# A change to a kernel

A Trainium2 kernel in raw Bass. Each change is traced through the code before it is run; then its result is given, and at the end why.

## The inputs

From the reference program:

~~~python
D_MODEL = 1024
BATCH = 1
SEQ = 256
DEPTH = 1
N_META = 16
BLK = 128
META_BLK = BLK
MLA_HEADS = 6
MLA_Q_RANK = 256
MLA_KV_RANK = 128
MLA_NOPE = 64
MLA_ROPE = 32
MLA_V = 64
ROPE_THETA = 10000.0
DIFF_HEADS = 4
DIFF_QK = 32
DIFF_V = 2 * DIFF_QK
SWA_HEADS = 6
SWA_KV_HEADS = 2
SWA_HD = 64
WINDOW = 128
REL_BUCKETS = 32
REL_MAX_DIST = 128
N_BIAS_HEADS = DIFF_HEADS + SWA_HEADS
D_FF = -(-(8 * D_MODEL) // (3 * 256)) * 256
NEG_INF = -1e30
IN_WIDTHS = (MLA_Q_RANK, MLA_KV_RANK, MLA_ROPE,
             DIFF_HEADS * 2 * DIFF_QK, DIFF_HEADS * 2 * DIFF_QK, DIFF_HEADS * DIFF_V,
             SWA_HEADS * SWA_HD, SWA_KV_HEADS * SWA_HD, SWA_KV_HEADS * SWA_HD)
D_IN = sum(IN_WIDTHS)
IN_OFFSETS = tuple(sum(IN_WIDTHS[:i + 1]) for i in range(len(IN_WIDTHS) - 1))
D_MIX = MLA_HEADS * MLA_V + DIFF_HEADS * DIFF_V + SWA_HEADS * SWA_HD
DN_HEADS = 8
DN_HEAD_DIM = 128
DN_W = DN_HEADS * DN_HEAD_DIM
DN_CONV = 4
DN_CHUNK = 64
NSA_HEADS = 16
NSA_GROUPS = 4
def setup_inputs(seed=0):
    out = dict(first_inputs(seed))
    for name, value in second_inputs(seed + 1).items():
        if name != "x":
            out[name + "_2"] = value
    return out
def setup_inputs(seed=0):
    import zlib
    import numpy as np
    out = dict(_drawn_inputs(seed))
    spreads = {}
    factors = {'attn_norm': 3.239,
     'mla_q_norm': 8.0,
     'mla_kv_norm': 8.0,
     'diff_lambda': 4.817,
     'diff_subln': 5.139,
     'swa_sinks': 22.869,
     'ffn_norm': 3.308,
     'norm_mix_2': 4.436,
     'dn_out_norm_2': 8.0,
     'nsa_q_norm_2': 8.0,
     'nsa_k_norm_cmp_2': 200.0,
     'nsa_k_norm_slc_2': 81.737,
     'nsa_k_norm_win_2': 92.607,
     'cmp_pos_k_2': 8.0,
     'cmp_pos_v_2': 29.24,
     'norm_mlp_2': 12.533}
    for name, (base, spread) in spreads.items():
        noise = np.random.default_rng([zlib.crc32(name.encode()), seed]).standard_normal(out[name].shape)
        drawn = base * np.exp(spread * noise) if base else spread * noise
        out[name] = __import__('jax').numpy.asarray(drawn.astype(out[name].dtype))
    for name, factor in factors.items():
        out[name] = (out[name] * factor).astype(out[name].dtype)
    return out
~~~

## The kernel

This version passes the check below. Parts that the changes do not touch are left out, as marked.

~~~python
import math
from contextlib import ExitStack
import numpy as np
import concourse.bass as bass
from concourse import mybir
F32 = mybir.dt.float32
I32 = mybir.dt.int32
F32R = mybir.dt.float32r
ALU = mybir.AluOpType
ACT = mybir.ActivationFunctionType
AXX = mybir.AxisListType.X
P = 128
D = 1024
KD = D // P
SEQ = 256
TT = SEQ // P
# ... lines 17 to 20 left out
MH, MQR, MKR, NOPE, ROPE, MV = 6, 256, 128, 64, 32, 64
DH, DQK, DV = 4, 32, 64
SH, SG, SD, WIN = 6, 2, 64, 128
BUCKETS, BH = 32, 10
# ... lines 25 to 29 left out
NSH, NSG, ND = 16, 4, 64
CL, CS, NC = 32, 16, 15
# ... lines 32 to 62 left out
for _n in FEATURES1:
    WIDTHS["in1_" + _n] = PIECE
# ... lines 65 to 68 left out
for _f in range(FT1):
    WIDTHS[f"gate.{_f}"] = WIDTHS[f"up1.{_f}"] = PIECE
    if _f % 4 == 3 or _f == FT1 - 1:
# ... lines 72 to 78 stand in the diff
    for _f in range(4 * _n, 4 * _n + 4):
        WIDTHS[f"up2.{_f}"] = PIECE
    if _n >= 1:
        for _f in range(4 * _n - 4, 4 * _n):
            WIDTHS[f"down2.{_f}"] = PIECE
for _f in range(28, 32):
# ... lines 85 to 91 stand in the diff
TURN = {n: sum((m in BY_POOL) == (n in BY_POOL) for m in PARTED[:i + 1]) for i, n in enumerate(PARTED)}
STARTS = {}
_at = 0
for _n, _w in WIDTHS.items():
    STARTS[_n] = _at
    _at += P * _w
TOTAL = _at
def build(nc, consts, params, weights, x, meta, out, line_dram):
    ctx = ExitStack()
    with ctx:
        def sb(name, shape, dt=F32):
            return ctx.enter_context(nc.sbuf_tensor(name, shape, dt))
        sems = {}
        def sem(name):
            if name not in sems:
                sems[name] = ctx.enter_context(nc.semaphore(name))
            return sems[name]
# ... lines 109 to 113 left out
        X = sb("X", [P, TT, D])
        hT = sb("hT", [P, 2, KD, ALL], F32R)
        ones = sb("ones", [P, P])
        st = sb("st", [P, 192])
        ARENA = 25472
        with nc.sbuf_tensor("arena", [P, ARENA], F32) as arena:
# ... lines 120 to 130 left out
        def par(name, rows=P):
            a, w = PARAM[name]
            return pbuf[0:rows, a:a + w]
        ident = cbuf[:, 0:P]
# ... lines 135 to 157 left out
        nsa = lay(0, [("PT", 2 * 4 * SEQ), ("Q", TT * D), ("qT", KD * SEQ), ("ksw", TT * 512), ("KT", 4 * SEQ),
# ... lines 159 to 177 left out
        def bank_of(name):
            return psum[:, jobs[name][0], :]
        job_piece = {}
        keep_ahead = {}
        def full(eng, name):
            if eng in keep_ahead:
                keep_ahead[eng](job_piece[name] + AHEAD)
            b, n = jobs[name]
            eng.wait_ge(bank_full[b], n + 1)
        def freed(eng, name):
            if eng in keep_ahead:
                keep_ahead[eng](job_piece[name] + AHEAD)
            b, n = jobs[name]
            eng.wait_ge(bank_free[b], n + 1)
        def release(ins, name):
            ins.then_inc(bank_free[jobs[name][0]], 1)
        counts = {}
        def signal(ins, name, by=1):
            ins.then_inc(sem(name), by)
            counts[name] = counts.get(name, 0) + by
            return counts[name]
        piece_used = {}
# ... lines 200 to 226 left out
        def groups_two():
            got = []
            for qt in range(TT):
                for g in range(NSG):
                    hs = list(range(4 * g, 4 * g + 4))
                    got.append(dict(kind="cmp", qt=qt, hs=hs, keys=NC, meta=NC, tiles=0, name=f"cmp{qt}_{g}"))
                    for kind in ("slc", "win"):
                        got.append(dict(kind=kind, qt=qt, hs=hs, keys=P * (qt + 1), meta=0, tiles=qt + 1,
# ... lines 235 to 243 stand in the diff
                n_maps = 0
            g["maps"] = [(h, c) for h in g["hs"] for c in range(2)] if g["kind"] == "dif" else [(h, 0) for h in g["hs"]]
            g["first"] = n_maps
            n_maps += len(g["maps"])
            g["last"] = n_maps
            g["per"] = 1 if g["kind"] == "dif" else min(len(g["maps"]), 512 // g["keys"])
        for G in (G1, G2):
            for i, g in enumerate(G):
# ... lines 252 to 264 left out
        def heads_qk(g, h, c):
# ... lines 266 to 281 left out
            slot = {"slc": 0, "win": 2}[g["kind"]] + (h // 4) % 2
# ... lines 283 to 293 left out
        def slabs(g):
            own, width = (att1, ALL) if g["kind"] in ("mla", "dif", "swa") else (nsa, SEQ)
            par_ = g["i"] % 2
            S = own["S"].rearrange("p (b m n) -> p b m n", b=2, m=4)[:, par_]
            PT = own["PT"].rearrange("p (b m n) -> p b m n", b=2, m=4)[:, par_]
# ... lines 299 to 302 left out
        gl = sb("gl", [P, TT, NH2])
        gcb = sb("gcb", [P, 64])
        hid = sb("hid", [P, 2, 60])
        kcT = sb("kcT", [P, 2, 16])
        vc = sb("vc", [16, 256])
        be = sig[:, 0:16].rearrange("p (t h) -> p t h", t=TT)
        sums = sb("sums", [P, 96])
        peaks = sb("peaks", [P, 96])
        npeaks = sb("npeaks", [P, 96])
# ... lines 312 to 317 stand in the diff
            return 2 * n if g["kind"] == "dif" else n
        def last_turn(g):
            per = 512 // (P * g["tiles"]) if g["tiles"] else 0
            return f"tt_{g['name']}_{(len(g['hs']) - 1) // per}" if per else f"tm_{g['name']}"
        block = ctx.enter_context(nc.Block())
        @block.tensor
        def _(pe):
            mm = nc.tensor.matmul
            taken = [0]
            def opened(name, bank=None):
                if bank is None:
                    bank = turn[0] % turn[1]
                    turn[0] += 1
                if used[bank]:
                    pe.wait_ge(bank_free[bank], used[bank])
                jobs[name] = (bank, used[bank])
                used[bank] += 1
                return psum[:, bank, :]
            def closed(ins, name):
                ins.then_inc(bank_full[jobs[name][0]], 1)
                job_piece[name] = taken[0]
            def whole(name):
                taken[0] = INDEX[name.split(".")[0] + ".0"]
                return loaded(pe, name)
            def split(name):
                taken[0] = INDEX[name] + 1
                pe.wait_ge(sem("split_pool" if name in BY_POOL else "split_vector"), TURN[name])
                return split_slot(name)
# ... lines 346 to 395 left out
            def turned(g):
# ... lines 397 to 409 left out
                per = 512 // (P * g["tiles"]) if g["tiles"] else 0
# ... lines 411 to 420 left out
            def weighted(g):
# ... lines 422 to 426 left out
                if g["tiles"]:
                    per = 512 // (P * g["tiles"])
# ... lines 429 to 560 left out
            def two_tokens(uname, tag, acts=hT):
                token_products(uname, [(f"{tag}_{t}", tiles2[t]) for t in range(TT)], acts)
            w = [half.rearrange("p (k n) -> p k n", k=KD) for half in split("small.0")]
            for t in range(TT):
                ps = opened(f"small_{t}")
                for k in range(KD):
                    last = three(ps[:, 0:64], [hT[:, s, k, tiles2[t]] for s in range(2)], [h[:, k, :] for h in w],
# ... lines 568 to 577 stand in the diff
                    piece = f"{uname}.{2 * n + j}"
                    last = feature_product(piece, tok, ps[:, SEQ * j:SEQ * j + SEQ])
                    if j == 0:
# ... lines 581 to 595 stand in the diff
                name = f"nqT_{k}"
                ps = opened(name)
# ... lines 598 to 603 stand in the diff
                name = f"nkT_{b}"
                ps = opened(name)
                for s in range(2):
                    for t in range(TT):
                        src = ksw[:, t, 256 * b + P * s:256 * b + P * s + P]
# ... lines 609 to 638 stand in the diff
            freed(pe, "nkT_0")
            freed(pe, "nkT_1")
# ... lines 641 to 652 stand in the diff
                for t in range(TT):
                    for q in range(2):
                        name = f"{tag}_{t}_{q}"
                        ps = opened(name)
                        for n in range(GH):
                            last = nc.tensor.transpose(ps[:, P * n:P * n + P], cv[:, w, GH * q + n, P * t:P * t + P], ident)
                        closed(last, name)
# ... lines 660 to 665 left out
            for t in range(TT):
                mm(ps[:, 8 * t:8 * t + 8], cst("upper"), gl[:, t, :], start=True, stop=True)
            closed(mm(ps[:, 16:24], ones[:, :], gl[:, 0, :], start=True, stop=True), "gc")
            pairs = [(t, q) for t in range(TT) for q in range(2)]
            for t, q in pairs:
                name = f"gr_{t}_{q}"
                ps = opened(name)
                for n in range(GH):
                    last = mm(ps[:, P * n:P * n + P], gl[:, t, GH * q + n:GH * q + n + 1].to_broadcast([P, P]),
                              cst("upper"), start=True, stop=True)
# ... lines 676 to 681 stand in the diff
                ps = opened(name)
                for j in range(2):
                    for t in range(TT):
                        at = SEQ * j + P * t
                        last = nc.tensor.transpose(ps[:, at:at + P], Kt[:, t, 2 * n + j, :], ident)
                closed(last, name)
            for n in range(4):
                freed(pe, f"knT_{n}")
            for t, q in pairs:
                for what in ("qk", "kk", "br"):
                    name = f"{what}_{t}_{q}"
                    ps = opened(name)
                    for n in range(GH):
                        h = GH * q + n
                        c = slice(P * t, P * t + P)
                        if what == "br":
                            last = mm(ps[:, P * n:P * n + P], be[:, t, h:h + 1].to_broadcast([P, P]), ident,
                                      start=True, stop=True)
                        else:
                            rhs = cv[:, 2, h, c] if what == "qk" else KnT[:, h, c]
                            last = mm(ps[:, P * n:P * n + P], KnT[:, h, c], rhs, start=True, stop=True)
                    closed(last, name)
            Xi = dn["Xi"].rearrange("p (g n) -> p g n", g=4)
# ... lines 705 to 710 stand in the diff
                pe.wait_ge(sem("y_new"), g + 1)
                for n in range(GH):
                    last = nc.tensor.transpose(ps[:, P * n:P * n + P], Yi[:, g, P * n:P * n + P], ident)
                closed(last, name)
            for lv in range(1, LEVELS):
                for g in range(4):
                    name = f"m{lv}_{g}"
                    ps = opened(name)
# ... lines 719 to 805 left out
        def _(sp):
# ... lines 807 to 809 left out
            for i, name in enumerate(PIECES):
                if i >= RAW:
# ... lines 812 to 814 left out
                    else:
                        sp.wait_ge(sem("split_pool" if before in BY_POOL else "split_vector"), TURN[before])
                w = WIDTHS[name]
                src = weights[STARTS[name]:STARTS[name] + P * w].rearrange("(p n) -> p n", p=P)
                sp.dma_start(raw[:, i % RAW, 0:w], src).then_inc(sem(f"piece_in{i % RAW}"), 16)
# ... lines 820 to 825 left out
        def _(act):
            A = nc.scalar.activation
            act.dma_start(cbuf[:, :], consts[:, 0:NCHELD]).then_inc(sem("const_in"), 16)
            act.dma_start(att1["causal"], consts[:, NCHELD:NEARLY]).then_inc(sem("const_in"), 16)
            act.dma_start(att1["S"][:, 0:NLATE - NEARLY], consts[:, NEARLY:NLATE]).then_inc(sem("const_in"), 16)
# ... lines 831 to 844 left out
            def turned_out(name_of, dst, width, gain=lambda k: None, parted=True):
                for k in range(KD):
                    name = name_of(k)
                    full(act, name)
                    g = gain(k)
                    src = bank_of(name)[:, 0:width]
                    out_ = dst[:, 0, k, 0:width] if parted else dst[:, k, 0:width]
                    ins = A(out_, src, ACT.Copy) if g is None else A(out_, src, ACT.Copy, scale=g)
                    if parted:
                        signal(ins, "turned_first")
                    else:
                        release(ins, name)
            def norm_sums(tag, base, junk):
                for t in range(TT):
                    signal(square_sums(X[:, t, :], base + t, junk[:, t, :]), tag)
# ... lines 860 to 867 stand in the diff
                if g["kind"] == "swa":
                    c0, c1 = g["first"], g["last"]
                    act.wait_ge(sem("sink_in"), g["swas"])
                    signal(A(difsum[:, c0:c1], difsum[:, c0:c1], ACT.Exp), "sink_exp")
            def probs_out(g):
                S, E, PT, PTm = slabs(g)
                G = G1 if g["kind"] in ("mla", "dif", "swa") else G2
                nm = len(g["hs"])
# ... lines 876 to 881 left out
                if g["tiles"]:
                    per = 512 // (P * g["tiles"])
# ... lines 884 to 919 left out
            act.dma_start(sz0[:, :, 0:META], shifted(DH, SH, 0, P, META)).then_inc(sem("bias_in"), 16)
            act.dma_start(sz0[:, :, META:144], shifted(DH, SH, 1, P + META, P)).then_inc(sem("bias_in"), 16)
            act.dma_start(sz1[:, :, 0:META], shifted(DH, SH, 0, 0, META)).then_inc(sem("bias_in"), 16)
            act.dma_start(sz1[:, :, META:ALL], shifted(DH, SH, 1, META, SEQ)).then_inc(sem("bias_in"), 16)
# ... lines 924 to 955 left out
            qT = one["qT"].rearrange("p (h n) -> p h n", h=MH)
# ... lines 957 to 988 left out
            turned_out(lambda k: f"norm3_{k}", hT, SEQ, lambda k: par("norm_mix")[:, k:k + 1])
            first_parts(job_piece["small_1"] + AHEAD)
            act.wait_ge(sem("small_in"), 1)
            signal(A(sig[:, :], sig[:, :], ACT.Exp, scale=-1.0), "small_exp")
            signal(A(soft[:, 16:32], soft[:, 16:32], ACT.Exp, scale=-1.0), "small_exp")
            signal(A(soft[:, 48:56], par("a_log"), ACT.Exp), "small_exp")
            act.wait_ge(sem("small_exp"), 3)
            signal(A(soft[:, 16:32], soft[:, 16:32], ACT.Ln, bias=1.0), "small_ln")
# ... lines 997 to 1024 stand in the diff
                    h = first + 2 * half + n
                    done = 8 * w + h + 1
                    act.wait_ge(sem("conv_raw"), done)
                    signal(A(cv[:, w, h, :], cv[:, w, h, :], ACT.Silu), "conv_done")
            def z_out(n):
                Z = dnp["Z"].rearrange("p (t n) -> p t n", t=TT)
                for t in range(TT):
# ... lines 1032 to 1046 stand in the diff
            for t in range(TT):
                for q in range(2):
                    name = f"qt2_{t}_{q}"
# ... lines 1050 to 1054 left out
            act.wait_ge(sem("gc_out"), 1)
            signal(A(gcb[:, 32:40], gcb[:, 8:16], ACT.Exp), "gc_exp")
            signal(A(gcb[:, 40:48], gcb[:, 24:32], ACT.Exp), "gc_exp")
# ... lines 1058 to 1067 stand in the diff
                full(act, f"x0_{g}")
                release(A(Xi[:, g, :], bank_of(f"x0_{g}"), ACT.Copy), f"x0_{g}")
            for lv in range(1, LEVELS):
                for g in range(4):
# ... lines 1072 to 1075 left out
                    release(A(M[:, g, :], bank_of(name), ACT.Copy), name)
# ... lines 1077 to 1081 left out
            for q in range(2):
                full(act, f"s1_{q}")
                ins = A(S1[:, GH * q:GH * q + GH, :], bank_of(f"s1_{q}"), ACT.Copy)
# ... lines 1085 to 1121 left out
        def _(pool):
# ... lines 1123 to 1128 left out
            for name in PARTED:
                if name in BY_POOL:
                    whole_piece = loaded(pool, name)
                    slot_free(pool, name)
                    first, second = split_slot(name)
                    nc.gpsimd.tensor_copy(first, whole_piece).then_inc(sem("pool_first"), 1)
# ... lines 1135 to 1164 left out
        def _(dve):
            V_ = nc.vector
            def link(ins):
                n = signal(ins, "vector_step")
                dve.wait_ge(sem("vector_step"), n)
            def step(ins):
                signal(ins, "vector_step")
            def settle():
                dve.wait_ge(sem("vector_step"), counts["vector_step"])
            at = [0]
            def second_parts(n):
                for name in PIECES[at[0]:n]:
# ... lines 1177 to 1179 left out
                    first, second = split_slot(name)
# ... lines 1181 to 1184 left out
            def turned_rest(name_of, dst, width, gain=lambda k: None):
                for k in range(KD):
# ... lines 1187 to 1190 left out
                    first, second = dst[:, 0, k, 0:width].bitcast(F32), dst[:, 1, k, 0:width]
                    src = bank_of(name)[:, 0:width]
                    g = gain(k)
                    if g is None:
                        release(V_.tensor_tensor(second, src, first, ALU.subtract), name)
                    else:
                        release(V_.scalar_tensor_tensor(out=second, in0=src, scalar=g, in1=first,
                                                        op0=ALU.mult, op1=ALU.subtract), name)
            turned = [0]
# ... lines 1200 to 1206 stand in the diff
                link(V_.tensor_tensor(a, a, b, ALU.mult))
                link(V_.scalar_tensor_tensor(out=y, in0=a, scalar=1.5, in1=y, op0=ALU.add, op1=ALU.mult))
            def inv_rms(dst, ssum, n, a, b, width):
                link(V_.tensor_scalar(ssum, ssum, 1.0 / n, EPS, ALU.mult, ALU.add))
                inv_sqrt(dst, ssum, a, b)
            def bc(ap, shape):
                return ap.unsqueeze(2).to_broadcast(shape)
            def norm_rows(tag, dst, sq_tag, count):
# ... lines 1215 to 1225 left out
            def peaks_of(g):
# ... lines 1227 to 1231 left out
                for n, (h, c) in enumerate(g["maps"]):
                    name = f"qk_{g['name']}_{n // g['per']}"
                    col = g["first"] + n
                    at = g["keys"] * (n % g["per"])
                    if n % g["per"] == 0:
                        full(dve, name)
                    ins = V_.tensor_tensor_reduce(out=map_slot(g, S, n), in0=bank_of(name)[:, at:at + g["keys"]],
                                                  in1=map_bias(g, h), scale=1.0, scalar=-3e38, op0=ALU.add, op1=ALU.max,
                                                  accum_out=peaks[:, col:col + 1])
                    if n % g["per"] == g["per"] - 1 or n == len(g["maps"]) - 1:
# ... lines 1242 to 1262 stand in the diff
                c0 = g["first"]
                name = f"pv_{g['name']}"
                off = {"mla": 0, "dif": 384, "swa": 640}[g["kind"]] + 64 * g["hs"][0]
                yo = y[:, g["qt"], off:off + 64 * nm]
                if g["kind"] == "dif":
# ... lines 1268 to 1276 left out
            def sinks_in(g):
                c0, c1 = g["first"], g["last"]
                dve.wait_ge(sem("sink_exp"), g["swas"])
                link(V_.tensor_tensor(sums[:, c0:c1], sums[:, c0:c1], difsum[:, c0:c1], ALU.add))
            def difference(g):
                S, E, PT, PTm = slabs(g)
                c0 = g["first"]
# ... lines 1284 to 1288 left out
                for n in range(2):
                    a, b = map_slot(g, E, 2 * n), map_slot(g, E, 2 * n + 1)
                    link(V_.tensor_scalar(a, a, difsum[:, c0 + 2 * n:c0 + 2 * n + 1], None, ALU.mult))
                    ins = V_.scalar_tensor_tensor(out=a, in0=b, scalar=difsum[:, c0 + 2 * n + 1:c0 + 2 * n + 2], in1=a,
# ... lines 1293 to 1307 left out
            lam = par("lam").rearrange("p (r n) -> p r n", r=4)
            for n in range(2):
                ins = V_.tensor_tensor_reduce(out=scr[:, 32 * n:32 * n + DQK], in0=lam[:, 2 * n, :], in1=lam[:, 2 * n + 1, :],
                                              scale=1.0, scalar=0.0, op0=ALU.mult, op1=ALU.add,
                                              accum_out=st[:, 10 + n:11 + n])
                signal(ins, "lamsum")
            dve.wait_ge(sem("lamexp"), 1)
# ... lines 1315 to 1320 stand in the diff
            qT = one["qT"].rearrange("p (h n) -> p h n", h=MH)
            cos, sin = cst("cos")[64:96, :], cst("sin")[64:96, :]
            full(dve, "p1_krA")
# ... lines 1324 to 1413 left out
            link(V_.tensor_scalar(sig[:, :], sig[:, :], 1.0, None, ALU.add))
            link(V_.reciprocal(sig[:, :], sig[:, :]))
            link(V_.scalar_tensor_tensor(out=soft[:, 0:16], in0=soft[:, 0:16], scalar=0.0, in1=soft[:, 16:32],
                                         op0=ALU.max, op1=ALU.add))
# ... lines 1418 to 1423 stand in the diff
                for t in range(TT):
                    freed(dve, f"nq{n}_{t}")
            link(V_.tensor_tensor(junk, nsa["Q"], nsa["Q"], ALU.mult))
            link(V_.tensor_reduce(st[:, 64:96], junk.rearrange("p (h d) -> p h d", d=ND), AXX, ALU.add))
            inv_rms(st[:, 96:128], st[:, 64:96], ND, st[:, 128:160], st[:, 160:192], 32)
            link(V_.tensor_scalar(st[:, 96:128], st[:, 96:128], ND ** -0.5, None, ALU.mult))
# ... lines 1430 to 1435 stand in the diff
            link(V_.tensor_reduce(st[:, 64:80], junk[:, 0:1024].rearrange("p (h d) -> p h d", d=ND), AXX, ALU.add))
            inv_rms(st[:, 80:96], st[:, 64:80], ND, st[:, 128:144], st[:, 160:176], 16)
            for t in range(TT):
                v = nsa["ksw"][:, 512 * t:512 * t + 512].rearrange("p (h d) -> p h d", d=ND)
                signal(V_.tensor_tensor(v, v, bc(st[:, 80 + 8 * t:88 + 8 * t], [P, 8, ND]), ALU.mult), "nk_norm")
            cv = nsa["cv"].rearrange("p (w h n) -> p w h n", w=3, h=NH2)
            taps = par("conv").rearrange("p (h j) -> p h j", j=4)
            def convolve(which, w, first, n):
                name = f"cv_{which}{first // 2 + n}"
                full(dve, name)
                both = [(first + 2 * n + j, bank_of(name)[:, SEQ * j:SEQ * j + SEQ]) for j in range(2)]
                for h, raw in both:
                    step(V_.tensor_scalar(cv[:, w, h, :], raw, taps[:, 8 * w + h, 3:4], None, ALU.mult))
                settle()
                for back in (1, 2, 3):
                    for h, raw in both:
                        o = cv[:, w, h, back:SEQ]
                        ins = V_.scalar_tensor_tensor(out=o, in0=raw[:, 0:SEQ - back], scalar=taps[:, 8 * w + h, 3 - back:4 - back],
                                                      in1=o, op0=ALU.mult, op1=ALU.add)
                        if back < 3:
                            step(ins)
                        else:
                            signal(ins, "conv_raw")
# ... lines 1459 to 1493 stand in the diff
                b_ = {"cmp": 0, "slc": 1, "win": 2}[g["kind"]]
                t = g["qt"]
                dve.wait_ge(sem("probs2"), g["last"])
                link(V_.reciprocal(st[:, 24:28], sums[:, c0:c0 + 4]))
                gates = sig[:, 16 + 48 * t:64 + 48 * t].rearrange("p (h b) -> p h b", b=3)[:, g["hs"][0]:g["hs"][0] + 4, b_]
# ... lines 1499 to 1502 left out
                o = nsa["O"].rearrange("p (t h d) -> p t h d", t=TT, h=NSH)[:, t, g["hs"][0]:g["hs"][0] + 4, :]
                ps = bank_of(name)[:, 0:256].rearrange("p (h d) -> p h d", h=4)
                f4 = bc(st[:, 24:28], [P, 4, ND])
                if b_ == 0:
                    release(V_.tensor_tensor(o, ps, f4, ALU.mult), name)
                    freed(dve, name)
                else:
                    tmp = scr[:, 0:256].rearrange("p (h d) -> p h d", h=4)
# ... lines 1511 to 1517 stand in the diff
                    peaks_of(G2[i + 1])
                if i >= 1:
                    finish_two(G2[i - 1])
                if i in extra:
                    convolve(*extra[i])
# ... lines 1523 to 1557 left out
            for t, q in pairs:
                name = f"gr_{t}_{q}"
                full(dve, name)
                for n in range(GH):
                    s_ = slice(P * n, P * n + P)
                    h = 8 * t + GH * q + n
                    ins = V_.tensor_scalar(E4[:, 2 * t + q, s_], bank_of(name)[:, s_], gcb[:, h:h + 1], 0.0, ALU.subtract, ALU.min)
# ... lines 1565 to 1642 left out
            for n in range(2):
                for t in range(TT):
                    s_ = slice(512 * n, 512 * n + 512)
# ... lines 1646 to 1650 left out
            for n in range(2):
                for t in range(TT):
                    s_ = slice(512 * n, 512 * n + 512)
# ... lines 1654 to 1664 left out
def shape_constants():
# ... lines 1666 to 1683 left out
    pos = (np.arange(TT)[None, :, None, None] * P + np.arange(P)[:, None, None, None])
# ... lines 1685 to 1688 left out
    half = BUCKETS // 2
# ... lines 1690 to 1713 left out
    for name, src in [("subln", "diff_subln"), ("nsa_q", "nsa_q_norm_2"), ("k_cmp", "nsa_k_norm_cmp_2"),
                      ("k_slc", "nsa_k_norm_slc_2"), ("k_win", "nsa_k_norm_win_2")]:
# ... lines 1716 to 1721 left out
    for name, src in [("pos_k", "cmp_pos_k_2"), ("pos_v", "cmp_pos_v_2")]:
# ... lines 1723 to 1730 left out
def laid_weights(a):
# ... lines 1732 to 1749 left out
    for n, what in enumerate(FEATURES1):
# ... lines 1751 to 1766 left out
    (q, k, v, z, _b, _a, nq, kc, vc, ks, vs, kw, vw, _g, gd, gn) = np.split(w, np.cumsum(sizes)[:-1], axis=1)
    nq = nq.reshape(D, 2, 8, ND).transpose(0, 2, 1, 3).reshape(D, D)
# ... lines 1769 to 1789 left out
def kernel(**inputs):
# ... lines 1791 to 1796 left out
    ins = {k: nc.dram_tensor(k, v.shape, F32, kind="ExternalInput").ap() for k, v in arrays.items()}
# ... lines 1798 to 1802 left out
~~~

## The check

Each version is built for the chip and then run in the instruction-level simulator with its race detector on. The run must end, and the outputs must be finite and agree with the reference within bounds. A version can fail by a data race, a semaphore race, a deadlock, NaN or inf, wrong values, a read of memory that it has not written, or a refusal by the build. The simulator fills memory that was never written with NaN and refuses most reads of bytes that still belong to an earlier tile.

## Change 1, to the kernel above

~~~diff
--- before.py
+++ after.py
@@ -72,7 +72,7 @@
         for _g in range(_f - _f % 4, _f + 1):
             WIDTHS[f"down1.{_g}"] = PIECE
 _pieces("small", 1, KD * 64)
-for _n in ["qnsa0", "qnsa1", "ksw", "vsw", "kvc", "dk0", "dk1", "cmp", "dv0", "dv1", "dq0", "dq1", "z0", "z1",
+for _n in ["kvc", "qnsa0", "qnsa1", "cmp", "ksw", "vsw", "dk0", "dk1", "dv0", "dv1", "dq0", "dq1", "z0", "z1",
            "gn0", "gn1", "pn0", "pn1", "gd0", "gd1", "pd0", "pd1", "out2_0", "out2_1"]:
     _pieces(_n, 4)
 for _n in range(8):
@@ -85,7 +85,7 @@
     WIDTHS[f"down2.{_f}"] = PIECE
 PIECES = list(WIDTHS)
 WHOLE = {n for n in PIECES if n.split(".")[0] in ("mla", "cmp")}
-BY_POOL = {n for n in PIECES if "." in n and n.split(".")[0] in ("dv0", "dv1", "dq0", "dq1", "z0", "z1")}
+BY_POOL = {n for n in PIECES if "." in n and n.split(".")[0] in ("dv1", "dq0", "dq1", "z0", "z1")}
 INDEX = {n: i for i, n in enumerate(PIECES)}
 PARTED = [n for n in PIECES if n not in WHOLE]
 PART = {n: i for i, n in enumerate(PARTED)}
@@ -235,9 +235,10 @@
                                         name=f"{kind}{qt}_{g}"))
             return got
         G1, G2 = groups_one(), groups_two()
-        FILLERS = [(w, p, first, n) for w, p in (("v", 1), ("q", 2)) for first in (0, 4) for n in range(2)]
-        FILLERS += [("z", n) for n in range(2)]
-        FILL = [2 * n for n in range(len(FILLERS))]
+        CONVOLVED = [(w, p, first, n) for w, p in (("v", 1), ("q", 2)) for first in (0, 4) for n in range(2)]
+        EARLY = CONVOLVED[:2]
+        FILLERS = CONVOLVED[2:]
+        FILL = [3 * n + 1 for n in range(len(FILLERS))]
         n_maps = 0
         for i, g in enumerate(G1 + G2):
             if i == len(G1):
@@ -312,6 +313,7 @@
         scr = sb("scr", [P, 514])
         kcn = nsa["O"][0:16, 0:256]
         difsum = sb("difsum", [P, 40])
+        nsinks = sb("nsinks", [P, 8])
         def map_slot(g, buf, n):
             return buf[:, n, 0:g["keys"]]
         def probs_slot(g, n):
@@ -568,10 +570,6 @@
                                  k == 0, k == KD - 1)
                 closed(last, f"small_{t}")
             piece_used["small.0"] = "small_1"
-            for n in range(2):
-                two_tokens(f"qnsa{n}", f"nq{n}")
-            two_tokens("ksw", "nk")
-            two_tokens("vsw", "nv")
             def feature_pair(uname, n, name):
                 ps = opened(name)
                 for j in range(2):
@@ -581,15 +579,37 @@
                         done_with(piece, last)
                 closed(last, name)
                 piece_used[piece] = name
+            def conv_half(which, place, first, n):
+                feature_pair(f"d{which}{first // 4}", n, f"cv_{which}{first // 2 + n}")
+            def z_half(n):
+                two_tokens(f"z{n}", f"z{n}")
             for n in range(2):
                 feature_pair("kvc", n, f"kvc_{n}")
-            def conv_half(uname, which, first, n):
-                feature_pair(uname, n, f"cv_{which}{first // 2 + n}")
-            for uname, first in (("dk0", 0), ("dk1", 4)):
-                for n in range(2):
-                    conv_half(uname, "k", first, n)
-            def z_half(n):
-                two_tokens(f"z{n}", f"z{n}")
+            for n in range(2):
+                two_tokens(f"qnsa{n}", f"nq{n}")
+            u = [whole(f"cmp.{n}").rearrange("p (l n) -> p l n", n=P) for n in range(4)]
+            blk = nsa["blk"].rearrange("p (s l n) -> p s l n", s=2, l=16)
+            freed(pe, "kvc_0")
+            freed(pe, "kvc_1")
+            ps = opened("hid")
+            for s in range(2):
+                for l in range(16):
+                    last = mm(ps[:, 64 * s:64 * s + 60], u[2 * s + l // 8][:, l % 8, :], blk[:, s, l, :], start=(l == 0), stop=(l == 15))
+            closed(last, "hid")
+            for n in range(4):
+                piece_used[f"cmp.{n}"] = "hid"
+            two_tokens("ksw", "nk")
+            freed(pe, "hid")
+            ps = opened("kvc2")
+            for s in range(2):
+                for g in range(NSG):
+                    slot = g if s else 2 * (g % 2) + g // 2
+                    last = mm(ps[0:NC, 256 * s + 64 * slot:256 * s + 64 * slot + 64], hid[:, s, 15 * g:15 * g + 15],
+                              par("w2k" if s == 0 else "w2v"), start=True, stop=True)
+            closed(last, "kvc2")
+            two_tokens("vsw", "nv")
+            for n in range(2):
+                conv_half("k", 0, 0, n)
             Q = nsa["Q"].rearrange("p (t n) -> p t n", t=TT)
             pe.wait_ge(sem("nq_norm"), 2)
             for k in range(KD):
@@ -598,6 +618,13 @@
                 for t in range(TT):
                     last = nc.tensor.transpose(ps[:, P * t:P * t + P], Q[:, t, P * k:P * k + P], ident)
                 closed(last, name)
+            for n in range(2):
+                conv_half("k", 0, 4, n)
+            ps = opened("kcT")
+            pe.wait_ge(sem("kc_norm"), 1)
+            for s in range(2):
+                last = nc.tensor.transpose(ps[:, 16 * s:16 * s + NC], kcn[0:NC, P * s:P * s + P], ident[0:NC, 0:NC])
+            closed(last, "kcT")
             ksw = nsa["ksw"].rearrange("p (t n) -> p t n", t=TT)
             pe.wait_ge(sem("nk_norm"), 2)
             for b in range(2):
@@ -609,30 +636,8 @@
                         at = SEQ * s + P * t
                         last = nc.tensor.transpose(ps[:, at:at + P], src, ident)
                 closed(last, name)
-            u = [whole(f"cmp.{n}").rearrange("p (l n) -> p l n", n=P) for n in range(4)]
-            blk = nsa["blk"].rearrange("p (s l n) -> p s l n", s=2, l=16)
-            freed(pe, "kvc_0")
-            freed(pe, "kvc_1")
-            ps = opened("hid")
-            for s in range(2):
-                for l in range(16):
-                    last = mm(ps[:, 64 * s:64 * s + 60], u[2 * s + l // 8][:, l % 8, :], blk[:, s, l, :], start=(l == 0), stop=(l == 15))
-            closed(last, "hid")
-            for n in range(4):
-                piece_used[f"cmp.{n}"] = "hid"
-            freed(pe, "hid")
-            ps = opened("kvc2")
-            for s in range(2):
-                for g in range(NSG):
-                    slot = g if s else 2 * (g % 2) + g // 2
-                    last = mm(ps[0:NC, 256 * s + 64 * slot:256 * s + 64 * slot + 64], hid[:, s, 15 * g:15 * g + 15],
-                              par("w2k" if s == 0 else "w2v"), start=True, stop=True)
-            closed(last, "kvc2")
-            ps = opened("kcT")
-            pe.wait_ge(sem("kc_norm"), 1)
-            for s in range(2):
-                last = nc.tensor.transpose(ps[:, 16 * s:16 * s + NC], kcn[0:NC, P * s:P * s + P], ident[0:NC, 0:NC])
-            closed(last, "kcT")
+            for what in EARLY:
+                conv_half(*what)
             freed(pe, "kcT")
             for k in range(KD):
                 freed(pe, f"nqT_{k}")
@@ -641,12 +646,7 @@
             freed(pe, "nv_0")
             freed(pe, "nv_1")
             pe.wait_ge(sem("alibi"), 16)
-            extra = {}
-            for i, what in zip(FILL, FILLERS):
-                if what[0] == "z":
-                    extra[i] = [lambda w=what: z_half(w[1])]
-                else:
-                    extra[i] = [lambda w=what: conv_half(f"d{w[0]}{w[2] // 4}", w[0], w[2], w[3])]
+            extra = {i: [lambda w=what: conv_half(*w)] for i, what in zip(FILL, FILLERS)}
             attention(G2, extra)
             cv = dnp["cv"].rearrange("p (w h n) -> p w h n", w=3, h=NH2)
             def cv_turn(w, tag):
@@ -676,6 +676,7 @@
                 closed(last, name)
             Kt = dn["Kt"].rearrange("p (t h n) -> p t h n", t=TT, h=NH2)
             KnT = dn["KnT"].rearrange("p (h n) -> p h n", h=NH2)
+            z_half(0)
             pe.wait_ge(sem("kn"), 4)
             for n in range(4):
                 name = f"knT_{n}"
@@ -705,6 +706,7 @@
             Yi = dn["Yi"].rearrange("p (g n) -> p g n", g=4)
             M = dn["M"].rearrange("p (g n) -> p g n", g=4)
             LTk = dn["DT"].rearrange("p (g n) -> p g n", g=4)
+            z_half(1)
             for g in range(4):
                 name = f"x0_{g}"
                 ps = opened(name)
@@ -860,8 +862,8 @@
             def exponentials(g):
                 S, E, PT, PTm = slabs(g)
                 tag = "probs1" if g["kind"] in ("mla", "dif", "swa") else "probs2"
+                act.wait_ge(sem("peak" + tag[-1]), g["i"] + 1)
                 for n in range(len(g["maps"])):
-                    act.wait_ge(sem("peak" + tag[-1]), g["first"] + n + 1)
                     col = g["first"] + n
                     signal(A(map_slot(g, E, n), map_slot(g, S, n), ACT.Exp, bias=npeaks[:, col:col + 1],
                              accum_out=sums[:, col:col + 1]), tag)
@@ -997,28 +999,6 @@
             Q = nsa["Q"].rearrange("p (t n) -> p t n", t=TT)
             ksw = nsa["ksw"].rearrange("p (t n) -> p t n", t=TT)
             VV = nsa["VV"].rearrange("p (t n) -> p t n", t=TT)
-            for n in range(2):
-                for t in range(TT):
-                    name = f"nq{n}_{t}"
-                    full(act, name)
-                    release(A(Q[:, t, 512 * n:512 * n + 512], bank_of(name), ACT.Copy), name)
-            for tag, dst in (("nk", ksw), ("nv", VV)):
-                for t in range(TT):
-                    full(act, f"{tag}_{t}")
-                    release(A(dst[:, t, :], bank_of(f"{tag}_{t}"), ACT.Copy), f"{tag}_{t}")
-            turned_out(lambda k: f"nqT_{k}", nsa["qT"].rearrange("p (k n) -> p k n", k=KD), SEQ, lambda k: par("nsa_q"),
-                       parted=False)
-            KT = nsa["KT"].rearrange("p (h n) -> p h n", h=4)
-            for b in range(2):
-                full(act, f"nkT_{b}")
-                release(A(KT[:, 2 * b:2 * b + 2, :], bank_of(f"nkT_{b}"), ACT.Copy, scale=par("k_slc" if b == 0 else "k_win")),
-                        f"nkT_{b}")
-            full(act, "hid")
-            hid_in = bank_of("hid")[:, 0:128].rearrange("p (s n) -> p s n", s=2)[:, :, 0:60]
-            release(A(hid[:, :, :], hid_in, ACT.Gelu_apprx_tanh), "hid")
-            full(act, "kcT")
-            release(A(kcT[:, :, 0:NC],
-                      bank_of("kcT")[:, 0:32].rearrange("p (s n) -> p s n", s=2)[:, :, 0:NC], ACT.Copy, scale=par("k_cmp")), "kcT")
             cv = dnp["cv"].rearrange("p (w h n) -> p w h n", w=3, h=NH2)
             def silu_conv(w, first, half):
                 for n in range(2):
@@ -1032,15 +1012,33 @@
                     name = f"z{n}_{t}"
                     full(act, name)
                     release(A(Z[:, t, 512 * n:512 * n + 512], bank_of(name), ACT.Silu), name)
-            for first in (0, 4):
-                for half in range(2):
-                    silu_conv(0, first, half)
-            extra = {}
-            for i, what in zip(FILL, FILLERS):
-                if what[0] == "z":
-                    extra[i] = [lambda w=what: z_out(w[1])]
-                else:
-                    extra[i + 1] = [lambda w=what: silu_conv(w[1], w[2], w[3])]
+            for n in range(2):
+                for t in range(TT):
+                    name = f"nq{n}_{t}"
+                    full(act, name)
+                    release(A(Q[:, t, 512 * n:512 * n + 512], bank_of(name), ACT.Copy), name)
+            full(act, "hid")
+            hid_in = bank_of("hid")[:, 0:128].rearrange("p (s n) -> p s n", s=2)[:, :, 0:60]
+            release(A(hid[:, :, :], hid_in, ACT.Gelu_apprx_tanh), "hid")
+            for tag, dst in (("nk", ksw), ("nv", VV)):
+                for t in range(TT):
+                    full(act, f"{tag}_{t}")
+                    release(A(dst[:, t, :], bank_of(f"{tag}_{t}"), ACT.Copy), f"{tag}_{t}")
+            turned_out(lambda k: f"nqT_{k}", nsa["qT"].rearrange("p (k n) -> p k n", k=KD), SEQ, lambda k: par("nsa_q"),
+                       parted=False)
+            full(act, "kcT")
+            release(A(kcT[:, :, 0:NC],
+                      bank_of("kcT")[:, 0:32].rearrange("p (s n) -> p s n", s=2)[:, :, 0:NC], ACT.Copy, scale=par("k_cmp")), "kcT")
+            KT = nsa["KT"].rearrange("p (h n) -> p h n", h=4)
+            for b in range(2):
+                full(act, f"nkT_{b}")
+                release(A(KT[:, 2 * b:2 * b + 2, :], bank_of(f"nkT_{b}"), ACT.Copy, scale=par("k_slc" if b == 0 else "k_win")),
+                        f"nkT_{b}")
+            for half in range(4):
+                silu_conv(0, 4 * (half // 2), half % 2)
+            for what in EARLY:
+                silu_conv(*what[1:])
+            extra = {i + 1: [lambda w=what: silu_conv(*w[1:])] for i, what in zip(FILL, FILLERS)}
             attention(G2, extra)
             full(act, "pv_" + G2[-1]["name"])
             act.dma_start(dn["level"], consts[:, NLATE:NCONST]).then_inc(sem("level_in"), 16)
@@ -1058,10 +1056,12 @@
             for g in range(4):
                 freed(act, f"gr_{g // 2}_{g % 2}")
                 signal(A(E4[:, g, :], E4[:, g, :], ACT.Exp), "dec_exp")
+            z_out(0)
             KnT = dn["KnT"].rearrange("p (h n) -> p h n", h=NH2)
             for n in range(4):
                 full(act, f"knT_{n}")
                 release(A(KnT[:, 2 * n:2 * n + 2, :], bank_of(f"knT_{n}"), ACT.Copy), f"knT_{n}")
+            z_out(1)
             Xi = dn["Xi"].rearrange("p (g n) -> p g n", g=4)
             M = dn["M"].rearrange("p (g n) -> p g n", g=4)
             for g in range(4):
@@ -1200,7 +1200,7 @@
             def inv_sqrt(y, v, a, b):
                 link(V_.tensor_scalar(y.bitcast(I32), v.bitcast(I32), -0.5, 1597463007.0, ALU.mult, ALU.add))
                 link(V_.tensor_scalar(b, v, -0.5, None, ALU.mult))
-                for _n in range(4):
+                for _n in range(3):
                     newton(y, a, b)
             def newton(y, a, b):
                 link(V_.tensor_tensor(a, y, y, ALU.mult))
@@ -1242,21 +1242,19 @@
                         release(ins, name)
                     else:
                         step(ins)
-                for n, (h, c) in enumerate(g["maps"]):
-                    name = f"qk_{g['name']}_{n // g['per']}"
-                    col = g["first"] + n
-                    freed(dve, name)
-                    if g["kind"] == "swa":
-                        ins = V_.tensor_scalar(npeaks[:, col:col + 1], peaks[:, col:col + 1], par("sinks")[:, h:h + 1], -1.0,
-                                               ALU.max, ALU.mult)
-                    else:
-                        ins = V_.tensor_scalar(npeaks[:, col:col + 1], peaks[:, col:col + 1], -1.0, None, ALU.mult)
-                    signal(ins, "peak" + tag)
+                for n in range(0, len(g["maps"]), g["per"]):
+                    freed(dve, f"qk_{g['name']}_{n // g['per']}")
+                if g["per"] > 1:
+                    settle()
+                c0, c1, h0 = g["first"], g["last"], g["hs"][0]
                 if g["kind"] == "swa":
-                    c0, c1, h0 = g["first"], g["last"], g["hs"][0]
-                    dve.wait_ge(sem("peak1"), c1)
-                    signal(V_.tensor_tensor(difsum[:, c0:c1], npeaks[:, c0:c1], par("sinks")[:, h0:h0 + c1 - c0], ALU.add),
-                           "sink_in")
+                    sinks = par("sinks")[:, h0:h0 + c1 - c0]
+                    signal(V_.scalar_tensor_tensor(out=npeaks[:, c0:c1], in0=peaks[:, c0:c1], scalar=-1.0,
+                                                   in1=nsinks[:, h0:h0 + c1 - c0], op0=ALU.mult, op1=ALU.min), "peak" + tag)
+                    dve.wait_ge(sem("peak1"), g["i"] + 1)
+                    signal(V_.tensor_tensor(difsum[:, c0:c1], npeaks[:, c0:c1], sinks, ALU.add), "sink_in")
+                else:
+                    signal(V_.tensor_scalar(npeaks[:, c0:c1], peaks[:, c0:c1], -1.0, None, ALU.mult), "peak" + tag)
             def finish_one(g):
                 y = att1["y"].rearrange("p (t n) -> p t n", t=TT)
                 nm = len(g["hs"])
@@ -1315,6 +1313,7 @@
             link(V_.tensor_tensor(st[:, 15:16], st[:, 13:14], st[:, 12:13], ALU.subtract))
             link(V_.tensor_scalar(st[:, 16:17], st[:, 15:16], -LAM0, None, ALU.add))
             link(V_.tensor_scalar(st[:, 20:21], par("subln"), 1.0 - LAM0, None, ALU.mult))
+            link(V_.tensor_scalar(nsinks[:, 0:SH], par("sinks"), -1.0, None, ALU.mult))
             turned_rest(lambda k: f"h1_{k}", hT, ALL, lambda k: par("attn_norm")[:, k:k + 1])
             rot = one["rot"].rearrange("p (a n) -> p a n", a=4)
             kT = one["kT"].rearrange("p (h n) -> p h n", h=MH)
@@ -1418,6 +1417,23 @@
             link(V_.tensor_scalar(soft[:, 48:56], soft[:, 48:56], -1.0, None, ALU.mult))
             signal(V_.tensor_tensor(gl[:, :, :], soft[:, 0:16].rearrange("p (t h) -> p t h", t=TT),
                                     soft[:, 48:56].unsqueeze(1).to_broadcast([P, TT, NH2]), ALU.mult), "gates")
+            blk = nsa["blk"].rearrange("p (s l g n) -> p s l g n", s=2, l=16, g=NSG)
+            for s_ in range(2):
+                name = f"kvc_{s_}"
+                full(dve, name)
+                for g in range(NSG):
+                    r = 64 * (g % 2)
+                    src = bank_of(name)[r:r + 64, SEQ * (g // 2):SEQ * (g // 2) + SEQ]
+                    for odd in range(2):
+                        o = 64 * odd
+                        view = bass.AP(tensor=src.tensor, offset=src.offset + odd,
+                                       ap=[src.ap[0], [2, 16], [CS, NC]])
+                        pos = par("pos_k" if s_ == 0 else "pos_v")[o:o + 64, :]
+                        ins = V_.tensor_tensor(blk[o:o + 64, s_, :, g, :], view, bc(pos, [64, 16, NC]), ALU.add)
+                        if g == NSG - 1 and odd == 1:
+                            release(ins, name)
+                        else:
+                            step(ins)
             Q = nsa["Q"].rearrange("p (t n) -> p t n", t=TT)
             junk = nsa["O"]
             for n in range(2):
@@ -1430,6 +1446,15 @@
             for t in range(TT):
                 v = Q[:, t, :].rearrange("p (h d) -> p h d", d=ND)
                 signal(V_.tensor_tensor(v, v, bc(st[:, 96 + 16 * t:112 + 16 * t], [P, NSH, ND]), ALU.mult), "nq_norm")
+            full(dve, "kvc2")
+            kv2 = bank_of("kvc2")
+            link(V_.tensor_copy(kcn[0:NC, :], kv2[0:NC, 0:256]))
+            release(V_.tensor_copy(vc[0:NC, :], kv2[0:NC, 256:512]), "kvc2")
+            link(V_.tensor_tensor(scr[0:NC, 0:256], kcn[0:NC, :], kcn[0:NC, :], ALU.mult))
+            link(V_.tensor_reduce(st[0:NC, 64:68], scr[0:NC, 0:256].rearrange("p (h d) -> p h d", d=ND), AXX, ALU.add))
+            inv_rms(st[0:NC, 68:72], st[0:NC, 64:68], ND, st[0:NC, 72:76], st[0:NC, 76:80], 4)
+            k4 = kcn[0:NC, :].rearrange("p (h d) -> p h d", d=ND)
+            signal(V_.tensor_tensor(k4, k4, bc(st[0:NC, 68:72], [NC, NSG, ND]), ALU.mult), "kc_norm")
             for t in range(TT):
                 freed(dve, f"nk_{t}")
             link(V_.tensor_tensor(junk[:, 0:1024], nsa["ksw"], nsa["ksw"], ALU.mult))
@@ -1459,35 +1484,10 @@
                     if back < 3:
                         settle()
                 release(V_.tensor_copy(scr[:, 512 + n:513 + n], bank_of(name)[:, 0:1]), name)
-            for first in (0, 4):
-                for n in range(2):
-                    convolve("k", 0, first, n)
-            blk = nsa["blk"].rearrange("p (s l g n) -> p s l g n", s=2, l=16, g=NSG)
-            for s_ in range(2):
-                name = f"kvc_{s_}"
-                full(dve, name)
-                for g in range(NSG):
-                    r = 64 * (g % 2)
-                    src = bank_of(name)[r:r + 64, SEQ * (g // 2):SEQ * (g // 2) + SEQ]
-                    for odd in range(2):
-                        o = 64 * odd
-                        view = bass.AP(tensor=src.tensor, offset=src.offset + odd,
-                                       ap=[src.ap[0], [2, 16], [CS, NC]])
-                        pos = par("pos_k" if s_ == 0 else "pos_v")[o:o + 64, :]
-                        ins = V_.tensor_tensor(blk[o:o + 64, s_, :, g, :], view, bc(pos, [64, 16, NC]), ALU.add)
-                        if g == NSG - 1 and odd == 1:
-                            release(ins, name)
-                        else:
-                            step(ins)
-            full(dve, "kvc2")
-            kv2 = bank_of("kvc2")
-            link(V_.tensor_copy(kcn[0:NC, :], kv2[0:NC, 0:256]))
-            release(V_.tensor_copy(vc[0:NC, :], kv2[0:NC, 256:512]), "kvc2")
-            link(V_.tensor_tensor(scr[0:NC, 0:256], kcn[0:NC, :], kcn[0:NC, :], ALU.mult))
-            link(V_.tensor_reduce(st[0:NC, 64:68], scr[0:NC, 0:256].rearrange("p (h d) -> p h d", d=ND), AXX, ALU.add))
-            inv_rms(st[0:NC, 68:72], st[0:NC, 64:68], ND, st[0:NC, 72:76], st[0:NC, 76:80], 4)
-            k4 = kcn[0:NC, :].rearrange("p (h d) -> p h d", d=ND)
-            signal(V_.tensor_tensor(k4, k4, bc(st[0:NC, 68:72], [NC, NSG, ND]), ALU.mult), "kc_norm")
+            for n in range(4):
+                convolve("k", 0, 4 * (n // 2), n % 2)
+            for what in EARLY:
+                convolve(*what)
             def finish_two(g):
                 c0 = g["first"]
                 name = f"pv_{g['name']}"
@@ -1511,7 +1511,7 @@
                     release(V_.tensor_tensor(tmp, ps, f4, ALU.mult), name)
                     freed(dve, name)
                     link(V_.tensor_tensor(o, o, tmp, ALU.add))
-            extra = {i: what for i, what in zip(FILL, FILLERS) if what[0] != "z"}
+            extra = dict(zip(FILL, FILLERS))
             peaks_of(G2[0])
             for i, g in enumerate(G2):
                 if i + 1 < len(G2):
~~~

### Trace

1. Hunks, in order.
- Piece order: "kvc" first, "cmp" before "ksw". BY_POOL loses "dv0".
- FILLERS becomes CONVOLVED[2:], six items; EARLY holds two; FILL is 1, 4, ..., 16.
- New tile `nsinks` [P, 8].
- PE: kvc, nq, hid, nk, kvc2, nv, two k convolutions, nqT, two more, kcT, nkT, EARLY; z halves move after G2.
- ACT: one `peak` wait per group; evacuations reordered; z_out moved.
- DVE: three Newton steps; one negated-peak instruction per group; `nsinks` written; the blk block moved before nq, and the kvc2 block placed between nq_norm and the nk squares; EARLY convolved before G2.

2. Can the weight feed stall? Piece order follows the new PE order: kvc, qnsa0, qnsa1, cmp, ksw, vsw, dk0, dk1, dv0. EARLY is ("v",1,0,0) and ("v",1,0,1), so dv0 is consumed next, and it is now split on ScalarE and VectorE. TURN is recomputed from BY_POOL, so its counts follow. z0 and z1 are taken after dq1 and before gn0, as listed. The slot-wait bodies and AHEAD are left out; no printed line shows a cycle.

3. Can the PE/ACT/DVE order form a cycle? PE's `freed(pe, "kvc_0")` before hid needs the DVE blk block, which now stands ahead of DVE's nq waits, so hid opens. ACT copies four nq banks, then Gelu on hid. PE's kvc2 needs `freed(pe, "hid")`, which ACT gives before it touches nk. DVE needs nq freed (ACT), then kvc2 (PE), then nk freed (ACT); each is produced without waiting for a later DVE step. nqT needs `nq_norm` 2, signalled before kvc2 on DVE. The convolution banks opened before nqT are released by `convolve`, after nk_norm, which needs only nk. The chain runs forward.

4. Do the peak semaphores count right? Each group now signals `peak1` or `peak2` once; ACT waits for `g["i"] + 1`, and the swa branch on DVE waits for the same number. Groups are issued in order on one engine, so group 0 gives 1, a middle group i gives i+1, and the last gives the group count. That agrees provided `g["i"]` is the index of `enumerate(G)`, which the loop header shows.

5. Is `peaks` complete before the joint negation? With per = 1 every map releases its bank, and `freed(dve, ...)` waits for each. With per > 1, non-final maps use `step`, and `settle()` waits for `vector_step`, while the final map of each bank is covered by `freed`. The read-after-write is covered, which matters since the Trainium skill's VectorE page says the pipeline drain does not make a same-engine read-after-write safe.

6. Is the sink formula the same? Old: -max(peak, sink). New: min(-peak, -sink) with `nsinks` = -sinks, written once under `link` before any peaks_of call. SH = 6 columns are written and `h0:h0 + c1 - c0` stays within 6. Values agree. Space grows by 32 bytes per partition.

7. Are three Newton steps enough? The bit-trick start is within a few percent; the error roughly squares, with a factor 1.5, per step: 3e-2, 2e-3, 5e-6, then float rounding. No meaningful loss.

8. Z: PE's z_half(0) comes after gr and before knT, ACT's z_out(0) after dec_exp and before knT; z_half(1) precedes x0 and z_out(1) precedes x0. The orders agree. hT is still the mixed activation there, as the following gn pieces are listed later.

9. Who writes `kcn`, and who else uses those bytes? `kcn = nsa["O"][0:16, 0:256]`, and on DVE `junk = nsa["O"]`. In the old order both uses of junk (the Q squares, then `junk[:, 0:1024]` for ksw) came before the kvc2 block wrote kcn. In the new order DVE runs:
- Q squares into junk, reduced, all under `link`;
- `V_.tensor_copy(kcn[0:NC, :], kv2[0:NC, 0:256])`;
- `signal(V_.tensor_tensor(k4, k4, ...), "kc_norm")`, which finishes kcn in rows 0..14, columns 0..255 of O;
- `freed(dve, "nk_0")` and `freed(dve, "nk_1")`;
- `link(V_.tensor_tensor(junk[:, 0:1024], nsa["ksw"], nsa["ksw"], ALU.mult))`, which writes all 128 rows, columns 0..1023 of O.
The last write covers every byte of kcn.

10. Does anything hold that write until PE has read kcn? PE reads it in `nc.tensor.transpose(..., kcn[0:NC, P * s:P * s + P], ...)` after `pe.wait_ge(sem("kc_norm"), 1)`. That wait orders the read after the k4 write only. DVE's waits between k4 and the junk write are the two nk banks, filled by PE before kvc2 and released by ACT after hid. PE reaches kcT only after kvc2, the nv products, two k convolutions, eight nqT transposes and two further convolutions. No `freed(dve, "kcT")` or similar stands before the junk write; the block between is printed in full. `keep_ahead` brings at most weight splitting, tied to pieces, and stands before the junk write only through the nk waits, which need no kcT.

11. Which access lands first? DVE can write junk as soon as nk is released, and PE has many matmuls and a wait for nq_norm before kcT. The likely result is that kcT transposes squares of ksw. No wait orders the overwrite after the PE read. The converse, DVE waiting for PE through convolutions, comes after the junk write, so it cannot order it.

12. Other reuse of O: `finish_two` writes O in G2, after PE's `freed(pe, "kcT")` and the attention matmuls, so that use is ordered. The st columns 64..79 of the kvc2 block are reused by the nk reduction, but the k4 read uses 68..71 while the reduce writes 64..79 after a linked junk multiply on the same engine, so k4 precedes it.

13. Ranking: the one firm fault is the overwriting of kcn in O by the ksw squares, with no wait that orders it after the PE transposes for kcT. The values would also be wrong in the compressed keys, but the race detector should meet the unordered pair first. The forecast is a data race.

Verdict before the run: it fails with a data race (chance of passing: 4 in 100).

### Result

The version failed with a data race.

~~~text
RaceCondition: Single-core race (core 0)
WRITE(arena) without proper synchronization with prior op WRITE(arena) which is DVE instruction #530, but this WRITE is only synchronized with DVE instructions through #529.
Prior Instruction I-10438 : DVE TensorTensor wait:S[vector_step]>=187 out=[dt.float32@arena_set+23424:[[25472, 15], [1, 256]]] in=[dt.float32@arena_set+23424:[[25472, 15], [1, 256]], dt.float32@st_set+68:[[192, 15], [1, 4], [0, 64]]] op=AluOpType.mult  update:S[kc_norm]++1
Current Instruction I-10441 : DVE TensorTensor wait:S[bank2_free]>=25 out=[dt.float32@arena_set+23424:[[25472, 128], [1, 1024]]] in=[dt.float32@arena_set+6144:[[25472, 128], [1, 1024]], dt.float32@arena_set+6144:[[25472, 128], [1, 1024]]] op=AluOpType.mult  update:S[vector_step]++1
~~~

## Trying a fix

Steps 9 and 10 found this: I-10438 is the `k4` write signalling `kc_norm`, I-10441 the `junk` write, both at arena+23424. The DVE pair trips first. Squaring ksw into columns 1024..2047 of `O` spares `kcn`, without a DVE wait.

~~~diff
--- before.py
+++ after.py
@@ -1458,6 +1458,6 @@
             for t in range(TT):
                 freed(dve, f"nk_{t}")
-            link(V_.tensor_tensor(junk[:, 0:1024], nsa["ksw"], nsa["ksw"], ALU.mult))
-            link(V_.tensor_reduce(st[:, 64:80], junk[:, 0:1024].rearrange("p (h d) -> p h d", d=ND), AXX, ALU.add))
+            link(V_.tensor_tensor(junk[:, 1024:2048], nsa["ksw"], nsa["ksw"], ALU.mult))
+            link(V_.tensor_reduce(st[:, 64:80], junk[:, 1024:2048].rearrange("p (h d) -> p h d", d=ND), AXX, ALU.add))
             inv_rms(st[:, 80:96], st[:, 64:80], ND, st[:, 128:144], st[:, 160:176], 16)
             for t in range(TT):
~~~

`O` holds TT * D = 2048 columns, from 23424 to the arena's end at 25472, so the upper half fits and misses `kcn`. The earlier Q squares and their reduction there are linked. No semaphore count or space total changes. The `st` reduction follows the linked squares, which come after `k4` on DVE. What remains is a second fault in the reordering, the piece feed or the moved Z work, whose layouts are partly left out. A pass is likely. Chance of passing: 80 in 100.

The patched version passed the check.

The run confirms that neither overlap is left. The patch cures the fault: the ksw squares no longer touch `kcn`, no wait is added, and no part of the change is given up. The try credits steps 9 and 10 with the reported pair, but step 10 looks only at the PE reads, not at the pair of VectorE writes. The patched version was not run on a chip.

## Why change 1 failed

The simulator's race detector does not take issue order on VectorE as order: of two overlapping writes there, the later needs a wait or an explicit drain that covers the earlier. The `k4` write signals only `kc_norm`, and the `freed` waits before the squares are on ACT's bank releases.

In the original kernel both uses of `junk` came first, under `link`, before `kcn` was written.

A chip would likely be harmed through the PE read: nothing printed holds the squares until kcT, while PE has products and transposes to do first (not run). The reported pair alone is a write after a write; the read-after-write that the Trainium skill page on VectorE reports as stale is a different case, so the harm argued here rests on the PE read.

The trace in hindsight. The forecast was right. Steps 9 and 10 decided it: the shared bytes, the moved block and the missing wait. The reported pair is different, though. Step 13 says "the race detector should meet the unordered pair first", meaning the PE transposes; the message names two VectorE writes, a pair the trace never called unordered. Step 10's "eight nqT transposes" is false: KD = 8 banks times TT = 2 gives 16. The pass of the patched version supports the closings of steps 3 to 8 and the `st` reuse in step 12 in the simulator. Step 2 rested on left-out slot waits, and step 8's claim about hT on unseen lines.

To carry over. When a block is moved between two uses of a scratch view, compare the byte ranges of its outputs with that scratch. Check that waits or explicit drains, direct or through other instructions, order the next overlapping write after the block's last writer, even on the same VectorE queue, and after its readers.
